# Redistribution of the modulation work (`turn`) over the projection steps of the attention layer

A Trainium2 kernel in Tile, reviewed for correctness before it was run.

## The reference

~~~python
import math
import jax, jax.numpy as jnp
from jax import lax
import numpy as np
D_MODEL = 1024
BATCH = 1
SEQ = 1024
DEPTH = 2
GRID_W = 64
CTX_LEN = 256
N_MIXERS = 2
MIXER_ATTN = 0
MIXER_POOL = 1
N_HEADS = 8
HEAD_DIM = 64
V_DIM = 2 * HEAD_DIM
QK_WIDTH = N_HEADS * 2 * HEAD_DIM
V_WIDTH = N_HEADS * V_DIM
ROPE_BASE = 10000.0
ROPE_PAIRS_PER_AXIS = HEAD_DIM // 4
POOL_WINDOWS = (2, 4, 8, 16)
N_POOL_GROUPS = len(POOL_WINDOWS)
POOL_GROUP = D_MODEL // N_POOL_GROUPS
D_FF = -(-8 * D_MODEL // (3 * 256)) * 256
Q_BLOCK = 128
ALPHA = (2.0 * DEPTH) ** 0.25
BETA = (8.0 * DEPTH) ** -0.25
LN_EPS = 1e-5
N_MOD = 6
N_ATTN_LAYERS = (DEPTH + 1) // 2
N_POOL_LAYERS = DEPTH // 2
kernel_name = "hybrid_diffattn_pool_dit_backbone"
def layer_norm(x, g, b):
    xf = x.astype(jnp.float32)
    mu = jnp.mean(xf, axis=-1, keepdims=True)
    var = jnp.mean(jnp.square(xf - mu), axis=-1, keepdims=True)
    return ((xf - mu) * lax.rsqrt(var + LN_EPS) * g + b).astype(x.dtype)
def adaln_params(cond, w_mod, b_mod):
    m = jax.nn.silu(cond) @ w_mod + b_mod
    return jnp.split(m, N_MOD, axis=-1)
def modulate(h, shift, scale):
    return h * (1 + scale) + shift
def axial_rope_tables(rows, dtype):
    row = jnp.repeat(jnp.arange(rows, dtype=jnp.float32), GRID_W)
    col = jnp.tile(jnp.arange(GRID_W, dtype=jnp.float32), rows)
    inv = jnp.power(ROPE_BASE, -jnp.arange(ROPE_PAIRS_PER_AXIS, dtype=jnp.float32) / ROPE_PAIRS_PER_AXIS)
    ang = jnp.concatenate([row[:, None] * inv, col[:, None] * inv], axis=-1)
    cos = jnp.cos(ang)[:, None, None, :].astype(dtype)
    sin = jnp.sin(ang)[:, None, None, :].astype(dtype)
    return cos, sin
def apply_rope(x, cos, sin):
    half = HEAD_DIM // 2
    x1, x2 = x[..., :half], x[..., half:]
    return jnp.concatenate([x1 * cos - x2 * sin, x1 * sin + x2 * cos], axis=-1)
def project_q(h, w_qkv):
    B, S = h.shape[:2]
    return (h @ w_qkv[:, :QK_WIDTH]).reshape(B, S, N_HEADS, 2, HEAD_DIM)
def project_kv(h, w_qkv):
    B, S = h.shape[:2]
    kv = h @ w_qkv[:, QK_WIDTH:]
    k = kv[..., :QK_WIDTH].reshape(B, S, N_HEADS, 2, HEAD_DIM)
    v = kv[..., QK_WIDTH:].reshape(B, S, N_HEADS, V_DIM)
    return k, v
def diff_softmax_mix(q, k, v, lam):
    s = jnp.einsum('bqhmd,bkhmd->bhmqk', q * (HEAD_DIM ** -0.5), k).astype(jnp.float32)
    p = jax.nn.softmax(s, axis=-1)
    a = p[:, :, 0] - lam * p[:, :, 1]
    return jnp.einsum('bhqk,bkhe->bqhe', a.astype(v.dtype), v)
def diff_head_out(o, subln_g, lam_init, w_o):
    B, Q = o.shape[:2]
    of = o.astype(jnp.float32)
    of = of * lax.rsqrt(jnp.mean(of * of, axis=-1, keepdims=True) + LN_EPS) * subln_g * (1.0 - lam_init)
    return of.astype(o.dtype).reshape(B, Q, V_WIDTH) @ w_o
def latent_diff_attention(q_l, k_all, v_all, lam):
    B, S = q_l.shape[:2]
    n_blk = S // Q_BLOCK
    qb = jnp.moveaxis(q_l.reshape(B, n_blk, Q_BLOCK, N_HEADS, 2, HEAD_DIM), 1, 0)
    ob = lax.map(lambda q: diff_softmax_mix(q, k_all, v_all, lam), qb)
    return jnp.moveaxis(ob, 0, 1).reshape(B, S, N_HEADS, V_DIM)
def multiscale_pool(h, w_pool, pool_scale):
    B, S, D = h.shape
    hf = h.astype(jnp.float32)
    cs = jnp.concatenate([jnp.zeros((B, 1, D), jnp.float32), lax.cumsum(hf, axis=1)], axis=1)
    t = jnp.arange(S)
    outs = []
    for g, w in enumerate(POOL_WINDOWS):
        lo = jnp.clip(t - w // 2, 0, S)
        hi = jnp.clip(t + w - w // 2, 0, S)
        cg = cs[..., g * POOL_GROUP:(g + 1) * POOL_GROUP]
        mean = (cg[:, hi] - cg[:, lo]) / (hi - lo).astype(jnp.float32)[None, :, None]
        outs.append(mean - hf[..., g * POOL_GROUP:(g + 1) * POOL_GROUP])
    pooled = jnp.stack(outs, axis=2).astype(h.dtype)
    y = jnp.einsum('bsgi,gio->bsgo', pooled, w_pool).reshape(B, S, D)
    return y * pool_scale
def swiglu(h, w_in, w_out):
    g, u = jnp.split(h @ w_in, 2, axis=-1)
    return (jax.nn.silu(g) * u) @ w_out
def reads_context(layer):
    return (layer % N_MIXERS) == MIXER_ATTN
def setup_inputs(seed: int = 0) -> dict:
    key = jax.random.key(seed)
    ks = jax.random.split(key, 16)
    D = D_MODEL
    f32 = jnp.float32
    return {
        "x": jax.random.normal(ks[0], (BATCH, SEQ, D), f32),
        "c": jax.random.normal(ks[1], (BATCH, D), f32),
        "ctx": jax.random.normal(ks[2], (BATCH, CTX_LEN, D), f32),
        "c_ctx": jax.random.normal(ks[3], (D,), f32),
        "w_mod": jax.random.normal(ks[4], (DEPTH, D, N_MOD * D), f32) * (0.5 * D ** -0.5),
        "b_mod": jax.random.normal(ks[5], (DEPTH, N_MOD * D), f32) * 0.01,
        "ln_g": 1.0 + 0.02 * jax.random.normal(ks[6], (DEPTH, 2, D), f32),
        "ln_b": 0.02 * jax.random.normal(ks[7], (DEPTH, 2, D), f32),
        "attn_w_qkv": jax.random.normal(ks[8], (N_ATTN_LAYERS, D, QK_WIDTH + QK_WIDTH + V_WIDTH), f32) * D ** -0.5,
        "attn_lambda": 0.1 * jax.random.normal(ks[9], (N_ATTN_LAYERS, 4, HEAD_DIM), f32),
        "attn_subln_g": 1.0 + 0.02 * jax.random.normal(ks[10], (N_ATTN_LAYERS, V_DIM), f32),
        "attn_w_o": jax.random.normal(ks[11], (N_ATTN_LAYERS, V_WIDTH, D), f32) * (V_WIDTH ** -0.5 * BETA),
        "pool_w": jax.random.normal(ks[12], (N_POOL_LAYERS, N_POOL_GROUPS, POOL_GROUP, POOL_GROUP), f32) * (POOL_GROUP ** -0.5 * BETA),
        "pool_scale": 0.5 + 0.05 * jax.random.normal(ks[13], (N_POOL_LAYERS, D), f32),
        "ffn_w_in": jax.random.normal(ks[14], (DEPTH, D, 2 * D_FF), f32) * D ** -0.5,
        "ffn_w_out": jax.random.normal(ks[15], (DEPTH, D_FF, D), f32) * (D_FF ** -0.5 * BETA),
    }
def reference(x, c, ctx, c_ctx, w_mod, b_mod, ln_g, ln_b, attn_w_qkv, attn_lambda, attn_subln_g,
              attn_w_o, pool_w, pool_scale, ffn_w_in, ffn_w_out):
    n_lat = x.shape[1]
    rows = n_lat // GRID_W
    cos, sin = axial_rope_tables(rows, x.dtype)
    h_ctx = ctx
    for i in range(DEPTH):
        mixer = i % N_MIXERS
        ctx_later = any(reads_context(j) for j in range(i + 1, DEPTH))
        sh1, sc1, g1, sh2, sc2, g2 = adaln_params(c[:, None, :], w_mod[i], b_mod[i])
        csh1, csc1, cg1, csh2, csc2, cg2 = adaln_params(c_ctx, w_mod[i], b_mod[i])
        hx = modulate(x, sh1, sc1)
        hc = modulate(h_ctx, csh1, csc1)
        if mixer == MIXER_ATTN:
            a = i // N_MIXERS
            lam_init = 0.8 - 0.6 * math.exp(-0.3 * i)
            lp = attn_lambda[a].astype(jnp.float32)
            lam = jnp.exp(jnp.sum(lp[0] * lp[1])) - jnp.exp(jnp.sum(lp[2] * lp[3])) + lam_init
            w_qkv = attn_w_qkv[a]
            k_c, v_c = project_kv(hc, w_qkv)
            q_l = apply_rope(project_q(hx, w_qkv), cos, sin)
            k_l, v_l = project_kv(hx, w_qkv)
            k_l = apply_rope(k_l, cos, sin)
            k_all = jnp.concatenate([k_c, k_l], axis=1)
            v_all = jnp.concatenate([v_c, v_l], axis=1)
            y_lat = diff_head_out(latent_diff_attention(q_l, k_all, v_all, lam),
                                  attn_subln_g[a], lam_init, attn_w_o[a])
            if ctx_later:
                q_c = project_q(hc, w_qkv)
                y_ctx = diff_head_out(diff_softmax_mix(q_c, k_c, v_c, lam),
                                      attn_subln_g[a], lam_init, attn_w_o[a])
        else:
            p = i // N_MIXERS
            y_lat = multiscale_pool(hx, pool_w[p], pool_scale[p])
            if ctx_later:
                y_ctx = multiscale_pool(hc, pool_w[p], pool_scale[p])
        x = layer_norm(ALPHA * x + g1 * y_lat, ln_g[i, 0], ln_b[i, 0])
        x = layer_norm(ALPHA * x + g2 * swiglu(modulate(x, sh2, sc2), ffn_w_in[i], ffn_w_out[i]),
                       ln_g[i, 1], ln_b[i, 1])
        if ctx_later:
            h_ctx = layer_norm(ALPHA * h_ctx + cg1 * y_ctx, ln_g[i, 0], ln_b[i, 0])
            h_ctx = layer_norm(ALPHA * h_ctx + cg2 * swiglu(modulate(h_ctx, csh2, csc2), ffn_w_in[i], ffn_w_out[i]),
                               ln_g[i, 1], ln_b[i, 1])
    return x
_drawn_inputs = setup_inputs
def setup_inputs(seed=0):
    import zlib
    import numpy as np
    out = dict(_drawn_inputs(seed))
    spreads = {}
    factors = {'ctx': 5.329, 'b_mod': 8.0, 'attn_lambda': 8.0, 'attn_subln_g': 33.722, 'pool_scale': 8.0}
    for name, (base, spread) in spreads.items():
        noise = np.random.default_rng([zlib.crc32(name.encode()), seed]).standard_normal(out[name].shape)
        drawn = base * np.exp(spread * noise) if base else spread * noise
        out[name] = __import__('jax').numpy.asarray(drawn.astype(out[name].dtype))
    for name, factor in factors.items():
        out[name] = (out[name] * factor).astype(out[name].dtype)
    return out
~~~

## The kernel before

This version passed the check below.

Parts that the change does not touch are left out, as marked.

~~~python
import math
from contextlib import ExitStack
import numpy as np
import concourse.bass as bass
import concourse.tile as tile
from concourse import mybir
from concourse.masks import make_identity
from concourse._compat import with_exitstack
F32 = mybir.dt.float32
F32R = mybir.dt.float32r
AF = mybir.ActivationFunctionType
ALU = mybir.AluOpType
AX = mybir.AxisListType
PSUM = bass.MemoryType.PSUM
DRAM = bass.MemoryType.DRAM
P = 128
D = 1024
KT = D // P
T = 1024
CTX = 256
TA = T + CTX
NH = 8
HD = 64
NTT = TA // P
FF = 2816
NFF = FF // P
DEPTH = 2
ALPHA = (2.0 * DEPTH) ** 0.25
EPS = 1e-5
LAM_INIT = 0.8 - 0.6 * math.exp(0.0)
QSCALE = HD ** -0.5
WINDOWS = (2, 4, 8, 16)
GRID_W = 64
ROPE_BASE = 10000.0
RAW, AOP, CT, QD = 6, 3, 8, 4
EDGE = 160
@with_exitstack
def backbone(ctx: ExitStack, tc: tile.TileContext, a: dict, out: bass.AP):
    nc = tc.nc
    V, S, G, PE, SP = nc.vector, nc.scalar, nc.gpsimd, nc.tensor, nc.sync
    const = ctx.enter_context(tc.tile_pool(name="const", bufs=1))
    def ctile(shape, name, dt=F32):
        return const.tile(shape, dt, name=name, tag=name)
# ... lines 44 to 62 left out
    modv = [ctile([P, 48], f"modv{l}") for l in range(2)]
    def small_loads(pool):
        lamv = pool.tile([P, 4, HD], F32, name="lamv", tag="lamv")
        SP.dma_start(lng, a["lng"])
        SP.dma_start(lnb, a["lnb"])
        SP.dma_start(subg, a["subg"])
        SP.dma_start(pscale, a["pscale"])
        SP.dma_start(lamv, a["lam"].partition_broadcast(P))
        prod = pool.tile([P, 2, HD], F32, name="lamprod", tag="lamprod")
        V.tensor_tensor(prod[:, 0, :], lamv[:, 0, :], lamv[:, 1, :], ALU.mult)
        V.tensor_tensor(prod[:, 1, :], lamv[:, 2, :], lamv[:, 3, :], ALU.mult)
        ls = ctile([P, 2], "lamsum")
        V.reduce_sum(ls, prod, axis=AX.X)
        le = ctile([P, 2], "lamexp")
        S.activation(le, ls, AF.Exp)
        V.scalar_tensor_tensor(neglam, le[:, 1:2], -LAM_INIT, le[:, 0:1], ALU.add, ALU.subtract)
    dram = ctx.enter_context(tc.tile_pool(name="dram", bufs=1, space=DRAM))
    q_d = [dram.tile([4, 2, 2, 32, T], F32, name=f"q_d{g}", tag=f"q_d{g}") for g in range(4)]
    k_d = [dram.tile([4, 2, 2, 32, TA], F32, name=f"k_d{g}", tag=f"k_d{g}") for g in range(4)]
    v_d = [dram.tile([4, P, NTT, P], F32, name=f"v_d{g}", tag=f"v_d{g}") for g in range(2)]
    def gemv_half(pool, psum, pstag, l, b, tags, bufs, wpool):
        acc = pool.tile([P, 512], F32, name="gacc", tag=tags[0], bufs=bufs[0])
        for k2 in range(KT // 2):
            wt = wpool.tile([P, 2, 512], F32, name="gw", tag=tags[1], bufs=bufs[1])
            SP.dma_start(wt, a["w_mod"][l, k2 * 2 * P:(k2 + 1) * 2 * P, b * 512:(b + 1) * 512]
                         .rearrange("(k p) f -> p k f", p=P))
            for i in range(2):
                k = 2 * k2 + i
                if k == 0:
                    V.tensor_scalar(acc, wt[:, i, :], sc_sb[:, 0, 0:1], None, ALU.mult)
                else:
                    V.scalar_tensor_tensor(acc, wt[:, i, :], sc_sb[:, k, 0:1], acc, ALU.mult, ALU.add)
        pg = psum.tile([P, 4, P], F32, name="pg", tag=pstag)
        for i in range(4):
            PE.matmul(pg[:, i, :], lhsT=acc[:, i * P:(i + 1) * P], rhs=ones_f, start=True, stop=True)
        V.tensor_tensor(modv[l][:, b * 4:(b + 1) * 4], pg[:, :, 0], bmod[:, l, b * 4:(b + 1) * 4], ALU.add)
    with ExitStack() as actx:
        pe = actx.enter_context(tc.tile_pool(name="pe", bufs=1, reuse_waits="tile"))
        pw = actx.enter_context(tc.tile_pool(name="pw", bufs=1, reuse_waits="tile"))
        pt_ = actx.enter_context(tc.tile_pool(name="pt", bufs=1, reuse_waits="tile"))
        pa = actx.enter_context(tc.tile_pool(name="pa", bufs=1, reuse_waits="tile"))
        psA = actx.enter_context(tc.tile_pool(name="psA", bufs=8, reuse_waits="tile", space=PSUM))
        def split_w(shape, src, scale=None):
            wr = pe.tile(shape, F32, name="wr", tag="wr", bufs=2)
            SP.dma_start(wr, src)
            wh = pw.tile(shape, F32R, name="wh", tag="wh", bufs=6)
            wl = pw.tile(shape, F32R, name="wl", tag="wl", bufs=6)
            if scale is None:
                S.copy(wh, wr)
                sub_hi(wl, wr, wh)
            else:
                S.activation(wh, wr, AF.Copy, scale=scale)
                flat = "p a b -> p (a b)"
                V.scalar_tensor_tensor(wl.rearrange(flat), wr.rearrange(flat), scale,
                                       wh.bitcast(F32).rearrange(flat), ALU.mult, ALU.subtract)
            return wh, wl
        def weights_v(g):
            parts = []
            for k2 in range(KT // 2):
                wh, wl = split_w([P, 2, 512], a["w_v"][g, :, 2 * k2:2 * k2 + 2, :])
                parts += [(wh[:, 0, :], wl[:, 0, :]), (wh[:, 1, :], wl[:, 1, :])]
            return parts
        def project_v(g, parts):
            for tt in list(range(2, NTT)) + [0, 1]:
                turn()
                ts_ = slice(tt * P, (tt + 1) * P)
                ps = psA.tile([P, 512], F32, name="mm", tag="mm")
                for k in range(KT):
                    wh, wl = parts[k]
                    PE.matmul(ps, lhsT=hT_hi[:, k, ts_], rhs=wh, start=(k == 0), stop=False)
                    PE.matmul(ps, lhsT=hT_hi[:, k, ts_], rhs=wl, start=False, stop=False)
                    PE.matmul(ps, lhsT=hT_lo[:, k, ts_], rhs=wh, start=False, stop=(k == KT - 1))
                vt = pa.tile([P, 4, P], F32, name="vt", tag="vt", bufs=3)
                S.copy(vt, ps.rearrange("p (h e) -> p h e", e=P))
                S.dma_start(v_d[g][:, :, tt].rearrange("h p e -> p h e"), vt)
        def mm3(ps, w, k, t0, n):
            wh, wl = w
            hi, lo = hT_hi[:, k, t0:t0 + n], hT_lo[:, k, t0:t0 + n]
            PE.matmul(ps[:, 0:n], lhsT=wh[:, k, :], rhs=hi, start=(k == 0), stop=False)
            PE.matmul(ps[:, 0:n], lhsT=wh[:, k, :], rhs=lo, start=False, stop=False)
            PE.matmul(ps[:, 0:n], lhsT=wl[:, k, :], rhs=hi, start=False, stop=(k == KT - 1))
        def weights_qk(kind, g):
            return [split_w([P, KT, P], a["w_qk"][kind, g, s], QSCALE if kind == 0 else None) for s in range(2)]
        def finish_qk(kind, g, t0, n, pp):
            dst = (q_d, k_d)[kind][g]
            ot = pe.tile([P, 2, 2, 512], F32R, name="ot", tag="ot", bufs=2)
            for s in range(2):
                hi, lo = ot[:, 0, s, 0:n], ot[:, 1, s, 0:n]
                if t0 < CTX:
                    S.copy(hi, pp[s][:, 0:n])
                    sub_hi(lo, pp[s][:, 0:n], hi)
                    continue
                cs = slice(t0 - CTX, t0 - CTX + n)
                ta = pe.tile([P, 512], F32, name="ta", tag="ta", bufs=2)
                tb = pe.tile([P, 512], F32, name="tb", tag="tb", bufs=2)
                V.tensor_tensor(ta, pp[s], cosT[:, cs], ALU.mult)
                V.tensor_tensor(tb, pp[1 - s], sinT[:, cs], ALU.mult)
                G.tensor_tensor(ta, ta, tb, ALU.subtract if s == 0 else ALU.add)
                S.copy(hi, ta)
                G.tensor_tensor(lo, ta, hi.bitcast(F32), ALU.subtract)
            tsl = slice(t0 - (CTX if kind == 0 else 0), t0 - (CTX if kind == 0 else 0) + n)
            for m in range(4):
                S.dma_start(dst[m, :, :, :, tsl].rearrange("s f d t -> d s f t"),
                            ot[m * 32:(m + 1) * 32, :, :, 0:n].bitcast(F32))
        SPANS = [(CTX, 512), (CTX + 512, 512), (0, CTX)]
        def project_qk(kind, g, spans, w):
            for (t0, n) in spans:
                pp = []
                for s in range(2):
                    ps = psA.tile([P, 512], F32, name="mm", tag="mm")
                    for k in range(KT):
                        mm3(ps, w[s], k, t0, n)
                    pp.append(ps)
                    turn()
                finish_qk(kind, g, t0, n, pp)
        def modulated(k, xk, sc, sh, t0, n):
            S.activation(xk, xk, AF.Identity, scale=sc, bias=sh)
            S.copy(hT_hi[:, k, t0:t0 + n], xk)
            G.tensor_tensor(hT_lo[:, k, t0:t0 + n], xk, hT_hi[:, k, t0:t0 + n].bitcast(F32), ALU.subtract)
        hT_hi = pt_.tile([P, KT, TA], F32R, name="hT_hi", tag="hT_hi")
        hT_lo = pt_.tile([P, KT, TA], F32R, name="hT_lo", tag="hT_lo")
        banks = [[psA.tile([P, 512], F32, name="mm", tag="mm") for _ in range(2)] for _ in range(3)]
        def modulate_latents(k):
            wm = pe.tile([P, KT, 256], F32, name="wm", tag="ot", bufs=2)
            if k == 0:
                for i in range(0, KT, 2):
                    SP.dma_start(wm[:, i:i + 2], a["w_mod0"][k, :, i:i + 2])
            else:
                SP.dma_start(wm, a["w_mod0"][k])
            xk = pa.tile([P, T], F32, name="xk", tag="xk", bufs=2)
            SP.dma_start(xk, a["xT"][k * P:(k + 1) * P, :])
            if k == 0:
                SP.dma_start(bmod, a["bmod"])
            acc = pa.tile([P, 2, 256], F32, name="acc", tag="gacc", bufs=2)
            for i in range(KT):
                if i < 2:
                    V.tensor_scalar(acc[:, i, :], wm[:, i, :], sc_sb[:, i, 0:1], None, ALU.mult)
                else:
                    V.scalar_tensor_tensor(acc[:, i % 2, :], wm[:, i, :], sc_sb[:, i, 0:1], acc[:, i % 2, :],
                                           ALU.mult, ALU.add)
            pm = psA.tile([P, 2, P], F32, name="pm", tag="mm")
            for i in range(2):
                for j in range(2):
                    PE.matmul(pm[:, i, :], lhsT=acc[:, j, i * P:(i + 1) * P], rhs=ones_f, start=(j == 0), stop=(j == 1))
            sh, sc = modv[0][:, k:k + 1], modv[0][:, 8 + k:9 + k]
            V.tensor_tensor(sh, pm[:, 0, 0:1], bmod[:, 0, k:k + 1], ALU.add)
            V.scalar_tensor_tensor(sc, pm[:, 1, 0:1], 1.0, bmod[:, 0, 8 + k:9 + k], ALU.add, ALU.add)
            modulated(k, xk, sc, sh, CTX, T)
        for k in range(KT + 2):
            if k < KT:
                modulate_latents(k)
            if k == 1:
                wk = weights_qk(1, 0)
                wq = weights_qk(0, 0)
                first = [(1, wk, 0), (1, wk, 1), (0, wq, 0)]
            if k == KT - 1:
                cosT = pe.tile([P, T], F32, name="cosT", tag="cosT")
                sinT = pe.tile([P, T], F32, name="sinT", tag="sinT")
                SP.dma_start(cosT, a["cosT"])
                SP.dma_start(sinT, a["sinT"])
                w1 = weights_qk(0, 1)
            if k >= 2:
                for (kind, w, c), pp in zip(first, banks):
                    for s in range(2):
                        mm3(pp[s], w[s], k - 2, *SPANS[c])
        for (kind, w, c), pp in zip(first, banks):
            finish_qk(kind, 0, *SPANS[c], pp)
        cx = []
        def load_context():
            for k2 in range(2):
                cx.append(pa.tile([P, 4, CTX], F32, name="xk", tag="xk", bufs=2))
                SP.dma_start(cx[-1], a["ctxT"][k2 * 512:(k2 + 1) * 512, :].rearrange("(k p) t -> p k t", p=P))
        def context():
            V.tensor_scalar(modx[:, 8:16], modx[:, 8:16], 1.0, None, ALU.add)
            for k2 in range(2):
                xk = cx[k2]
                for k in range(4 * k2, 4 * k2 + 4):
                    modulated(k, xk[:, k % 4, :], modx[:, 8 + k:9 + k], modx[:, k:k + 1], 0, CTX)
        GWL = 3
        turns = [(b, k2, 1) for b in range(4) for k2 in range(4)] + [(b, k2, 0) for b in range(4, 12) for k2 in range(4)]
        loaded, todo, summed = [], [], []
        def load_rows():
            if len(loaded) < len(turns):
                b, k2, _ = turns[len(loaded)]
                loaded.append(pa.tile([P, 2, 512], F32, name="gw", tag="gw", bufs=GWL + 1))
                SP.dma_start(loaded[-1], a["w_mod"][0, k2 * 2 * P:(k2 + 1) * 2 * P, b * 512:(b + 1) * 512]
                             .rearrange("(k p) f -> p k f", p=P))
        def sum_rows():
            acc, b, j = todo.pop()
            pg = psA.tile([P, 4, P], F32, name="pg", tag="mm")
            for i in range(4):
                PE.matmul(pg[:, i, :], lhsT=acc[:, i * P:(i + 1) * P], rhs=ones_f, start=True, stop=True)
            summed.append((calls[0] + (1 if j and b == 3 else 3), pg, b, j))
        def vector():
            _, pg, b, j = summed.pop(0)
            V.tensor_tensor((modx if j else modv[0])[:, b * 4:(b + 1) * 4], pg[:, :, 0], bmod[:, 0, b * 4:(b + 1) * 4], ALU.add)
            if j and b == 3:
                context()
        done, calls = [0], [0]
        accs = [None]
        quiet = [0]
        def turn():
            if quiet[0]:
                quiet[0] -= 1
                return
            calls[0] += 1
            if summed and summed[0][0] <= calls[0]:
                vector()
            if todo:
                sum_rows()
            if done[0] == 12 and not cx:
                load_context()
            if done[0] == len(turns):
                return
            b, k2, j = turns[done[0]]
            load_rows()
            wt = loaded[done[0]]
            for i in range(2):
                k = 2 * k2 + i
                if k == 0:
                    accs[0] = pa.tile([P, 512], F32, name="gacc", tag="gacc", bufs=2)
                    V.tensor_scalar(accs[0], wt[:, i, :], sc_sb[:, 0, j:j + 1], None, ALU.mult)
                else:
                    V.scalar_tensor_tensor(accs[0], wt[:, i, :], sc_sb[:, k, j:j + 1], accs[0], ALU.mult, ALU.add)
            if k2 == 3:
                todo.append((accs[0], b, j))
            done[0] += 1
        steps = [(0, 0, SPANS[1:2])] + [(0, g, SPANS[0:2]) for g in range(1, 4)] + [(2, 0, None), (1, 0, SPANS[2:])]
        steps += [(1, g, SPANS) for g in range(1, 4)] + [(2, 1, None)]
        for _ in range(GWL):
            load_rows()
        def weights(kind, g):
            return weights_v(g) if kind == 2 else weights_qk(kind, g)
        w = wq
        for si, (kind, g, spans) in enumerate(steps):
            nxt = None
            if si + 1 < len(steps):
                nxt = w1 if si == 0 else weights(*steps[si + 1][0:2])
            if si == 1:
                small_loads(pa)
            if si == 3:
                quiet[0] = 2
            if kind == 2:
                project_v(g, w)
            else:
                project_qk(kind, g, spans, w)
            w = nxt
        assert not todo and done[0] == len(turns)
        while summed:
            vector()
    edge = ctx.enter_context(tc.tile_pool(name="edge", bufs=1, side="right"))
    edge.tile([P, EDGE // 4], F32, name="edge", tag="edge")
    phh = ctx.enter_context(tc.tile_pool(name="phh", bufs=1, side="right", reuse_waits="tile"))
    pwt = ctx.enter_context(tc.tile_pool(name="pwt", bufs=1, side="right", reuse_waits="tile"))
    def raw(shape):
        return pwt.tile(shape, F32, name="raw", tag="raw", bufs=RAW)
    def parts(hi, lo, src, eng=None):
        S.copy(hi, src)
        (eng or V).tensor_tensor(lo, src, hi.bitcast(F32), ALU.subtract)
    def form(src):
        t = pwt.tile([P, 2, 4, P], F32R, name="aop", tag="aop", bufs=AOP)
        parts(t[:, 0], t[:, 1], src)
        return t
    def raw_o(d):
        wr = raw([P, KT, P])
        SP.dma_start(wr, a["w_o"][d])
        return wr
    sg = ctile([P, 1], "sg")
    V.tensor_scalar(sg, subg, 1.0 - LAM_INIT, None, ALU.mult)
    on = [[phh.tile([P, NH, 512], F32R, name=f"on{t}", tag=t) for t in ts] for ts in (("H0", "H1"), ("H3", "H4"))]
    with ExitStack() as bctx:
        pq = bctx.enter_context(tc.tile_pool(name="pq", bufs=1, reuse_waits="tile"))
        pb = bctx.enter_context(tc.tile_pool(name="pb", bufs=1, reuse_waits="tile"))
        psB = bctx.enter_context(tc.tile_pool(name="psB", bufs=1, space=PSUM, reuse_waits="tile"))
        def misc(shape):
            return psB.tile(shape, F32, name="misc", tag="misc", bufs=2)
        class Tile:
            def __init__(self, h, t, kk, qd, vv):
                self.h, self.t, self.kk, self.qd, self.vv = h, t, kk, qd, vv
                self.e, self.sm = [None, None], [None, None]
            def score(self, m):
                ps = psB.tile([P, 1536], F32, name=f"s{m}", tag=f"s{m}")
                q0 = (self.t % 4) * P
                for (lo_, hi_) in ((0, 512), (512, 1024), (1024, 1280)):
                    for s in range(2):
                        PE.matmul(ps[:, lo_:hi_], lhsT=self.qd[:, m, s, q0:q0 + P], rhs=self.kk[:, m, lo_:hi_],
                                  start=(s == 0), stop=(s == 1))
                mx = pb.tile([P, 1], F32, name="mx", tag="mx", bufs=4)
                V.tensor_reduce(mx, ps[:, 0:TA], axis=AX.X, op=ALU.max, negate=True)
                sm = pb.tile([P, 1], F32, name=f"sm{m}", tag=f"sm{m}", bufs=4)
                e = pb.tile([P, TA], F32, name=f"e{m}", tag=f"e{m}", bufs=3)
                S.activation(e, ps[:, 0:TA], AF.Exp, bias=mx, accum_out=sm)
                V.reciprocal(sm, sm)
                if m == 0:
                    G.tensor_scalar(e, e, sm, 1.0, ALU.mult, ALU.mult)
                else:
                    V.tensor_scalar(sm, sm, neglam, None, ALU.mult)
                self.e[m], self.sm[m] = e, sm
            def combine(self):
                V.scalar_tensor_tensor(self.e[0], self.e[1], self.sm[1], self.e[0], ALU.mult, ALU.add)
            def transpose(self, kbs):
                if kbs[0] == 0:
                    self.at = pb.tile([P, NTT, P], F32, name="at", tag="at", bufs=3)
                for kb in kbs:
                    n = min(4, NTT - kb)
                    pt = misc([P, 4, P])
                    for j in range(n):
                        PE.transpose(pt[:, j, :], self.e[0][:, (kb + j) * P:(kb + j + 1) * P], ident)
                    S.copy(self.at[:, kb:kb + n, :], pt[:, 0:n, :])
            def values(self):
                av = misc([P, P])
                for kb in range(NTT):
                    PE.matmul(av, lhsT=self.at[:, kb, :], rhs=self.vv[:, kb, :], start=(kb == 0), stop=(kb == NTT - 1))
                sq = pb.tile([P, P], F32, name="sq", tag="sq", bufs=2)
                rs = pb.tile([P, 1], F32, name="rs", tag="rs", bufs=2)
                self.o = pb.tile([P, P], F32, name="o", tag="o", bufs=6)
                V.tensor_copy(self.o, av)
                S.activation(sq, self.o, AF.Square, accum_out=rs)
                G.tensor_scalar(rs, rs, 1.0 / P, EPS, ALU.mult, ALU.add)
                G.tensor_tensor(rs, rs, mhalf[:, 0:1], ALU.pow)
                G.tensor_scalar(self.o, self.o, rs, 1.0, ALU.mult, ALU.mult)
        def gather(tiles):
            h, c = tiles[0].h, tiles[0].t // 4
            pt = misc([P, 512])
            for i, t in enumerate(tiles):
                PE.transpose(pt[:, i * P:(i + 1) * P], t.o, ident)
            hi, lo = on[c][0][:, h, :], on[c][1][:, h, :]
            S.activation(hi, pt, AF.Copy, scale=sg)
            V.scalar_tensor_tensor(lo, pt, sg, hi.bitcast(F32), ALU.mult, ALU.subtract)
        seq = []
        def step(i):
            n = len(seq)
            if i < n:
                seq[i].score(0)
            if 2 <= i <= n + 1:
                seq[i - 2].transpose((0,))
            if 3 <= i <= n + 2:
                seq[i - 3].values()
            if i >= 7 and (i - 7) % 4 == 0:
                gather(seq[i - 7:i - 3])
            if 1 <= i <= n:
                seq[i - 1].combine()
            if i < n:
                seq[i].score(1)
            if 2 <= i <= n + 1:
                seq[i - 2].transpose((4, 8))
        for h in range(NH):
            g, hl = h // 2, h % 2
            kk = pq.tile([P, 2, TA], F32R, name="kk", tag="kk", bufs=2)
            SP.dma_start(kk.bitcast(F32), k_d[g][2 * hl:2 * hl + 2].rearrange("m s f d t -> (s f d) m t"))
            qds = []
            for c in range(2):
                qd = pq.tile([P, 2, 2, 512], F32R, name="qd", tag="qd", bufs=3)
                for m in range(2):
                    for r in range(2):
                        SP.dma_start(qd[r * 64:(r + 1) * 64, m].bitcast(F32),
                                     q_d[g][2 * hl + m, :, :, :, c * 512:(c + 1) * 512]
                                     .rearrange("s f d t -> (f d) s t"))
                qds.append(qd)
                if c == 0:
                    vv = pq.tile([P, NTT, P], F32, name="vv", tag="vv", bufs=2)
                    SP.dma_start(vv, v_d[h // 4][h % 4])
            for t in range(8):
                seq.append(Tile(h, t, kk, qds[t // 4], vv))
                step(len(seq) - 1)
        wo_raw = [raw_o(d) for d in range(RAW)]
        wo_form = [form(wo_raw[0][:, 4 * q:4 * q + 4]) for q in range(2)]
        for i in range(len(seq), len(seq) + 4):
            step(i)
    pz = ctx.enter_context(tc.tile_pool(name="pz", bufs=1, side="right", reuse_waits="tile"))
    phx = ctx.enter_context(tc.tile_pool(name="phx", bufs=1, side="right", reuse_waits="tile"))
    pf = ctx.enter_context(tc.tile_pool(name="pf", bufs=1, reuse_waits="tile"))
    psM = ctx.enter_context(tc.tile_pool(name="psM", bufs=4, space=PSUM, reuse_waits="tile"))
    psL = ctx.enter_context(tc.tile_pool(name="psL", bufs=4, space=PSUM, reuse_waits="tile"))
    def bank():
        return psM.tile([P, 512], F32, name="mm", tag="mm")
    def lbank():
        return psL.tile([P, 512], F32, name="ln", tag="ln")
    zT = pz.tile([P, KT, T], F32, name="zT", tag="zT")
    chunk = [slice(0, 512), slice(512, 1024)]
    def ct():
        return pf.tile([P, 512], F32, name="ct", tag="ct", bufs=CT)
    def s1():
        return pf.tile([P, 512], F32, name="s1", tag="s1", bufs=2)
    def quad(dt=F32R):
        return pf.tile([P, 2, 512], dt, name="quad", tag="quad", bufs=QD)
    def row_tile():
        return pf.tile([P, D], F32, name="xn", tag="quad", bufs=QD)
    def ln_rows(t, dst):
        t0 = t * P
        st = pf.tile([P, 2, 6], F32, name="st", tag="st", bufs=4)
        pp = []
        for hf in range(2):
            p_ = lbank()
            for j in range(4):
                PE.transpose(p_[:, j * P:(j + 1) * P], zT[:, hf * 4 + j, t0:t0 + P], ident)
            V.bn_stats(st[:, hf, :], p_)
            pp.append(p_)
        mv = pf.tile([P, 2], F32, name="mv", tag="mv", bufs=4)
        V.bn_aggr(mv, st.rearrange("p a b -> p (a b)"))
        V.tensor_scalar(mv[:, 1:2], mv[:, 1:2], EPS / (ALPHA * ALPHA), None, ALU.add)
        G.tensor_tensor(mv[:, 1:2], mv[:, 1:2], mhalf[:, 0:1], ALU.pow)
        nb = pf.tile([P, 1], F32, name="nb", tag="nb", bufs=4)
        V.scalar_tensor_tensor(nb, mv[:, 0:1], -1.0, mv[:, 1:2], ALU.mult, ALU.mult)
        for hf in range(2):
            S.activation(dst[:, hf * 512:(hf + 1) * 512], pp[hf], AF.Identity, bias=nb, scale=mv[:, 1:2])
    def h_form(s):
        tag = ("H0", "H1", "x0", "H3", "H4", "x1", "x2")[s]
        return (phx if tag[0] == "x" else phh).tile([P, KT, 512], F32R, name=f"H{s}", tag=tag)
    def rows_of(t0, t1):
        rows = []
        for t in range(t0, t1):
            rows.append(row_tile())
            ln_rows(t, rows[-1])
        return rows
    def features(rows, k):
        p_ = lbank()
        for t, r in enumerate(rows):
            PE.transpose(p_[:, t * P:(t + 1) * P], r[:, k * P:(k + 1) * P], ident)
        return p_[:, 0:len(rows) * P]
    def to_x(k, cs, li, p_):
        S.activation(zT[:, k, cs], p_, AF.Identity, bias=lnb[:, li, k:k + 1], scale=lng[:, li, k:k + 1])
    def modulated(dst, k, p_, M):
        gm, bm = M
        S.activation(dst, p_, AF.Identity, bias=bm[:, k:k + 1], scale=gm[:, k:k + 1])
    def put(H, i, s, t, eng=None):
        parts(H[s][:, i, :], H[s][:, 4 + i, :], t, eng)
    def forms_first(li, M, H, rows, ks):
        if not H:
            H += [h_form(0), h_form(1), phx.tile([P, KT, 512], F32, name="h", tag="x0"), None, None, None, None]
        for k in ks:
            p_ = features(rows, k)
            modulated(H[2][:, k, :], k, p_, M)
            to_x(k, chunk[0], li, p_)
            put(H, k % 4, k // 4, H[2][:, k, :], G)
    def forms_second(li, M, H):
        rows = rows_of(4, 8)
        H[3] = phh.tile([P, KT, 512], F32, name="hB", tag="H3")
        H[5:7] = [h_form(s) for s in range(5, 7)]
        for i in range(4):
            for k in (i, i + 4):
                p_ = features(rows, k)
                modulated(H[3][:, k, :], k, p_, M)
# ... lines 506 to 546 left out
    def mm3(p_, wh, wl, xh, xl, first, last):
        PE.matmul(p_, lhsT=wh, rhs=xh, start=first, stop=False)
        PE.matmul(p_, lhsT=wh, rhs=xl, start=False, stop=False)
        PE.matmul(p_, lhsT=wl, rhs=xh, start=False, stop=last)
    class Made:
        def __init__(self, l, early):
            self.l, self.r, self.s1 = l, [], []
            self.forms = {}
            places = [phx.tile([P, 4, 2, 4, P], F32R, name="made", tag=t) for t in ("x2", "x1")[:1 + early]]
# ... lines 556 to 597 left out
    H = []
# ... lines 599 to 611 left out
    def ffn(l, gate, li, M, H, made, beside=None, after=None):
        class Half:
# ... lines 614 to 669 left out
            def result(self, q, p_, add, o, sg=None):
# ... lines 671 to 677 left out
                V.tensor_tensor(o, o, sg, ALU.mult)
                return o if q == 0 and not self.sg else self.at(o)
            @staticmethod
            def at(o):
# ... lines 682 to 684 left out
        def outp(d, cs, terms):
            p_ = bank()
            n = cs.stop - cs.start
            for t, (ws, at, ts) in enumerate(terms):
                w = ws[d // 2]
                for j in range(2):
                    e = 2 * (d % 2) + j
                    mm3(p_[:, 0:n], w[:, 0, e], w[:, 1, e], at[j][:, 0, ts], at[j][:, 1, ts],
                        t == 0 and j == 0, t == len(terms) - 1 and j == 1)
            accumulate(d, cs, p_[:, 0:n], gate)
        def out_raw(g, hf):
# ... lines 696 to 698 left out
        def out_weights(g, pool, tag):
            w = pool.tile([P, 4, 2, 4, P], F32R, name="wl", tag=tag)
# ... lines 701 to 706 left out
        for g in range(G2):
            last = g == G2 - 1
            sg = []
            if g == 0 or last:
# ... lines 711 to 715 left out
                if last:
                    keep = phh.tile([P, 2, 2, 512], F32R, name="keep", tag="H0")
# ... lines 718 to 784 left out
    def ln_to_pool(t0, t1):
        for t in range(t0, t1):
            if t % 4 == 0:
                xr[t // 4] = phh.tile([P, 4, D], F32, name=f"xr{t // 4}", tag=("H4", "H3")[t // 4])
# ... lines 789 to 800 left out
    NT = T // P
    zero_r = pf.tile([P, 512], F32R, name="zero_r", tag="gacc", bufs=1)
    V.memset(zero_r.bitcast(F32), 0.0)
    def pool_group(t0, n, g):
        wr = raw([P, 2, 256])
        SP.dma_start(wr, a["pool_w"][g].rearrange("(i p) o -> p i o", p=P))
        pt = phx.tile([P, 6, 512], F32R, name="pt", tag=f"x{g % 3 if t0 == 0 else 1}")
# ... lines 808 to 814 left out
        for i in range(2):
# ... lines 816 to 818 left out
            pd = bank()[:, 0:n]
            PE.matmul(pd, lhsT=zero_r[:, 0:P], rhs=zero_r[:, 0:n], start=True, stop=False)
            tiles = [t for t in range(own[0] - 1, own[-1] + 2) if 0 <= t < NT]
            for n_, t in enumerate(tiles):
# ... lines 823 to 825 left out
                PE.matmul(pd[:, lo_ - t0:hi_ - t0], lhsT=xr[t // 4][:, t % 4, ks],
                          rhs=band[:, kind, lo_ - t * P + 8:hi_ - t * P + 8],
                          start=False, stop=(n_ == len(tiles) - 1))
            S.activation(ph[:, i, :], pd, AF.Copy, scale=A1[:, k:k + 1])
            V.scalar_tensor_tensor(pl_[:, i, :], pd, A1[:, k:k + 1], ph[:, i, :].bitcast(F32),
# ... lines 831 to 837 left out
    H = []
# ... lines 839 to 842 left out
    rows = rows_of(0, 4)
    made = Made(1, False)
    for g in range(4):
        pool_group(512, 512, g)
# ... lines 847 to 849 left out
    def last_norm(t0, t1):
        if t0 == 0:
            gb.append(phh.tile([P, 2, D], F32, name="gb", tag="H3"))
            SP.dma_start(gb[0], a["lnlast"].partition_broadcast(P))
        if t0 % 4 == 0:
            xo.append(phx.tile([P, 4, D], F32, name="xo", tag=("x2", "x0")[t0 // 4]))
# ... lines 856 to 864 left out
def _rope_tables():
# ... lines 866 to 868 left out
    col = np.tile(np.arange(GRID_W, dtype=np.float32), rows)
    inv = np.power(np.float32(ROPE_BASE), -np.arange(pairs, dtype=np.float32) / np.float32(pairs)).astype(np.float32)
    ang = np.concatenate([row[:, None] * inv, col[:, None] * inv], axis=-1)
    return [np.ascontiguousarray(np.tile(f(ang).T, (4, 1)), np.float32) for f in (np.cos, np.sin)]
# ... lines 873 to 886 left out
def kernel(**inputs):
# ... lines 888 to 919 left out
    }
    nc = _bacc.Bacc("TRN2", target_bir_lowering=False, num_devices=1, dynamic_dma_scratch_size=1024)
    aps = {n: nc.dram_tensor(f"in_{n}", v.shape, mybir.dt.from_np(v.dtype), kind="ExternalInput").ap()
           for n, v in arrays.items()}
    o = nc.dram_tensor("out_0", (T, D), F32, kind="ExternalOutput").ap()
# ... lines 925 to 929 left out
~~~

## The change

The layer-0 modulation products are computed in slices, one per `turn()`, spread between the matmul groups of the Q, K and V projections. This version starts the slices more gently: each of the three early Q steps skips its first two calls, so the Vector engine can finish the rotary work. The slices put off this way are recovered in the last V projection, where a `twice` flag runs two slices per call. The total number of slices and the final assertion are meant to stay as they were.

~~~diff
--- before.py
+++ after.py
@@ -259,9 +259,9 @@
             if j and b == 3:
                 context()
         done, calls = [0], [0]
         accs = [None]
-        quiet = [0]
+        quiet, twice = [0], [False]
         def turn():
             if quiet[0]:
                 quiet[0] -= 1
                 return
@@ -286,8 +286,10 @@
                     V.scalar_tensor_tensor(accs[0], wt[:, i, :], sc_sb[:, k, j:j + 1], accs[0], ALU.mult, ALU.add)
             if k2 == 3:
                 todo.append((accs[0], b, j))
             done[0] += 1
+            if twice[0] and k2 % 2 == 0:
+                turn()
         steps = [(0, 0, SPANS[1:2])] + [(0, g, SPANS[0:2]) for g in range(1, 4)] + [(2, 0, None), (1, 0, SPANS[2:])]
         steps += [(1, g, SPANS) for g in range(1, 4)] + [(2, 1, None)]
         for _ in range(GWL):
             load_rows()
@@ -299,10 +301,11 @@
             if si + 1 < len(steps):
                 nxt = w1 if si == 0 else weights(*steps[si + 1][0:2])
             if si == 1:
                 small_loads(pa)
-            if si == 3:
+            if si in (1, 2, 3):
                 quiet[0] = 2
+            twice[0] = si == len(steps) - 1
             if kind == 2:
                 project_v(g, w)
             else:
                 project_qk(kind, g, spans, w)
~~~

## The check

The check is the build for the chip, then a run in the instruction-level simulator with its race detector on. The run must end, and the outputs must be finite and agree with the reference within bounds. The ways it can end:

A. it passes
B. a data race: two accesses to the same memory (SBUF, PSUM or DRAM) that nothing orders, a PSUM bank conflict among them
C. a semaphore race: a wait that different increments can meet, or an increment or clear that is not ordered with a wait and can change what the wait sees
D. deadlock or hang: instructions wait on each other for ever, whether the build finds the cycle, the simulator stops, or the run times out
E. NaN or inf turns up in an output or on the way
F. wrong values: finite, but they differ from the reference by more than the check allows
G. a read of memory that was never written or still holds another tile's data, or an access out of bounds
H. the build refuses the kernel: no space, an operand or instruction that the hardware rules do not allow, or a check of the builder such as low-precision accumulation
I. the chip stops the program with an error

## The review, before the run

The change moves trace order only. Tile derives its ordering from that order, so the question is whether each consumer is still traced after its producer.

**Total work.** `turns` has 16 context slices and 32 latent slices, 48 in all. Calls per step are 2, 4, 4, 4, 10, 2, 6, 6, 6, 10. With two quiet calls in steps 1, 2 and 3, the live calls before the last step are 2+2+2+2+10+2+18 = 38, so `done` is 38 there.

Slice 38 is b=9, k2=2. It recurses into slice 39 (k2=3), which does not recurse. Five outer calls cover slices 38 to 47, and the sixth runs the last `sum_rows`. `assert not todo and done[0] == len(turns)` holds, and `while summed: vector()` drains the rest. Safe.

**Recursion and slots.** `load_rows` still loads one tile per slice in order, three ahead, with `bufs=GWL + 1`. `todo` never holds more than one entry, because the next call sums it before another k2=3. `accs[0]` is replaced only at k2=0, and `gacc` has two slots. `pg` takes one of eight `mm` slots and is read by `vector()` within a few calls. No slot cycle found.

**When the context becomes ready.** This is the place that deserves the least trust. `context()` is the only writer of `hT_hi[:, k, 0:256]` and `hT_lo[:, k, 0:256]`; `modulate_latents` writes only from `CTX` on. `context()` runs inside `vector()` when `j and b == 3`.

The last context slice finishes in live call 16. `sum_rows` for b=3 runs in call 17 and records a due call of `calls[0] + 1` = 18. Earlier entries fall due at 8, 12 and 16, so the queue does not delay it. `context()` is therefore traced in live call 18.

Before the change, steps 0 to 3 made 2+4+4+2 = 12 live calls. Step 4, `project_v(0)`, made calls 13 to 22. Call 18 fell at token tile 7, ahead of the context tiles.

After the change, steps 0 to 3 make only 2+2+2+2 = 8 live calls, and step 4 makes calls 9 to 18. The order is `list(range(2, NTT)) + [0, 1]`:

- tiles 2 to 9 take calls 9 to 16;
- tile 0 takes call 17;
- tile 1 takes call 18.

Tile 0's matmuls, `lhsT=hT_hi[:, k, ts_]` with columns 0 to 127, are traced after call 17 and before call 18. No write to those columns precedes them. Tile 1 is correct by one call, and step 5's context K projection is also correct.

`load_context` runs in call 13, when `done` is 12. The data has been requested, but the modulated form does not exist yet.

**Consequence.** Tile sees the read first and makes the later `context()` write wait for it, so this is an ordered read of unwritten data and not a race. No earlier tile in the shown code owns those bytes. The simulator therefore supplies NaN.

The contraction over K makes all of `ps` NaN. `S.copy(vt, ...)` carries it to `v_d[0][:, :, 0]`, and `values()` multiplies it at kb=0 for heads 0 to 3 and every query. `w_o` then spreads it over every output. The event is a read of never-written memory, so a tool that names it as such would give G; with NaN fill, the first visible symptom is a non-finite value.

**Other points checked.**
- PSUM groups keep their `start` and `stop` flags, and no bank is shared between open groups.
- Shapes, dtypes and DMA patterns are untouched.
- The last step consumes no modulation value from the doubled slices.
- No explicit semaphore appears in the changed code.

Chances: A 2%, B 1%, C 0%, D 1%, E 50%, F 3%, G 42%, H 1%, I 0%.

Forecast: E.

## The result

The version read memory that it had not written, or went out of bounds.

~~~text
RuntimeError: Attempt to read data for sbuf tensor hT_hi_107 (id: 20) accessed memory that's uninitialized
~~~

## The repair

A later version passed the same check. Against the failing version:

~~~diff
--- before.py
+++ after.py
@@ -297,19 +297,19 @@
             return weights_v(g) if kind == 2 else weights_qk(kind, g)
         w = wq
         for si, (kind, g, spans) in enumerate(steps):
             nxt = None
             if si + 1 < len(steps):
                 nxt = w1 if si == 0 else weights(*steps[si + 1][0:2])
             if si == 1:
                 small_loads(pa)
             if si in (1, 2, 3):
-                quiet[0] = 2
+                quiet[0] = 1
             twice[0] = si == len(steps) - 1
             if kind == 2:
                 project_v(g, w)
             else:
                 project_qk(kind, g, spans, w)
             w = nxt
         assert not todo and done[0] == len(turns)
         while summed:
             vector()
~~~

## Why

**The fault.** The failing version changes `if si == 3:` to `if si in (1, 2, 3):` and leaves `quiet[0] = 2`. Six early calls of `turn()` are now skipped instead of two. `turn()` also decides when `context()` is traced, so the context part of `hT_hi` (columns 0 to 255) is written later in the program than its first reader.

**When the context is written.** `modulate_latents` fills `hT_hi` only from column `CTX` on. Columns 0 to 255 are written only by `context()`, which `vector()` calls when `j and b == 3`. The 16 context slices take live calls 1 to 16. Call 17 runs `sum_rows()` for b=3, and its due call is `calls[0] + 1` = 18. The earlier entries fall due at 8, 12 and 16, so nothing delays it. `context()` is traced in live call 18.

**When it is read.** `project_v` calls `turn()` before each tile's matmuls, in the order `list(range(2, NTT)) + [0, 1]`. Tile 0 is ninth. With n live calls before step 4, tile 0 follows call n + 9, so n must be at least 9.

| Version | Calls in steps 0 to 3 | n | Tile 0 follows call |
|---|---|---|---|
| before | 2+4+4+2 | 12 | 21 |
| failing | 2+2+2+2 | 8 | 17 |
| repaired | 2+3+3+3 | 11 | 20 |

In the failing version, tile 0's matmuls with `lhsT=hT_hi[:, k, ts_]` are traced after call 17 and before call 18. They read columns 0 to 127, which nothing has written. Tile orders accesses by the order in which the code makes them, so the later write waits for the read. This is why the report is an uninitialised read and not a race. Tile 1 follows call 18 and is safe. The first matmul of tile 0 uses `hT_hi`, which agrees with the tensor in the message.

**The repair.** `quiet[0] = 1` is its only changed line. It skips three calls in all, so `context()` comes at the seventh token tile, tile 8, ahead of tiles 0 and 1. This cures the order; it does not silence the check. The margin is two calls, against three before the change, and nothing in the code asserts it.

**What is unrelated.** The `twice` lines act only in the last step, and the repaired version keeps them and passes. In the failing version they were needed for the totals: 38 + 10 = 48 calls would leave the last sum in `todo`. After the repair, 41 + 10 = 51 calls would suffice without them (not run).

**Not settled.** The message names the tensor but no instruction or columns; tile 0 comes from the count above.

## On a chip

Yes: the matmuls would take whatever bytes lay in those columns, and the values of 128 context tokens for heads 0 to 3 would be wrong in `v_d[0]`, which every query of those heads reads. This rests on the code; what SBUF would hold there is not shown, so the size of the error is unknown.

## The review in hindsight

The review found the cause exactly. The deciding step was to number the live calls and set them against the tile order: "tile 0 takes call 17; tile 1 takes call 18", with `context()` in call 18. The run bears this out as far as the tensor name goes.

It then chose the wrong letter, E at 50% over G at 42%. The step that went wrong is "with NaN fill, the first visible symptom is a non-finite value". That assumed the simulator lets the read through and shows only its results, although the first half of the same sentence had already described the event as "a read of never-written memory".

The order of events pointed to G. G in the list names a read of memory that was never written, and tile 0's read of `hT_hi` comes before any NaN can reach `ps`, `vt` or an output. All the bytes that tile 0 takes from `hT_hi` are unwritten, so the bad read is the earliest event of the chain. The simulator stopped on a read of `hT_hi` with "accessed memory that's uninitialized".

## What to carry to other kernels

When side work is spread over calls inside a main loop, skipping or moving calls can also move the writes that the work triggers. Number the calls, find the one that traces the producer, and compare it with the call before the first consumer; totals that still add up prove nothing about this. Under automatic dependency tracking, a read traced before its write stays before it, and the simulator here reported the read itself before any bad output.
